# Start-up sequence: issue order of the first input loads and of the small constant set-up instructions on the Activation and SP queues

A Trainium2 kernel in Tile, reviewed for correctness before it was run.

## The reference

~~~python
import jax, jax.numpy as jnp
from jax import lax
import numpy as np
D_MODEL = 2048
BATCH = 1
SEQ = 256
DEPTH = 2
N_EVEN = (DEPTH + 1) // 2
N_ODD = DEPTH // 2
RMS_EPS = 1e-6
NEG_BIG = -1e30
MLSTM_WIDTH = D_MODEL // 2
MLSTM_HEADS = 4
MLSTM_DV = MLSTM_WIDTH // MLSTM_HEADS
MLSTM_DK = MLSTM_DV // 2
MLSTM_CHUNK = 64
F_BIAS_INIT = 3.0
RNN_WIDTH = D_MODEL // 2
RNN_BLOCKS = 8
RNN_BLOCK = RNN_WIDTH // RNN_BLOCKS
CONV_WIDTH = 4
CONV_LEFT = 2
RGLRU_C = 8.0
IN_SIZES = (MLSTM_HEADS * MLSTM_DK,
            MLSTM_HEADS * MLSTM_DK,
            MLSTM_WIDTH,
            MLSTM_WIDTH,
            4 * MLSTM_HEADS,
            RNN_WIDTH,
            RNN_WIDTH)
IN_SPLITS = tuple(sum(IN_SIZES[:i + 1]) for i in range(len(IN_SIZES) - 1))
D_IN = sum(IN_SIZES)
ATTN_HEADS = 16
ATTN_DH = D_MODEL // ATTN_HEADS
DILATED_PATTERNS = ((128, 1), (512, 4), (2048, 16))
ATTN_BLOCK = 64
ALIBI_MAX_BIAS = 8.0
D_FF = ((8 * D_MODEL + 3 * 256 - 1) // (3 * 256)) * 256
kernel_name = 'hybrid_mlstm_rglru_dilated_encoder'
def rmsnorm(x, g):
    xf = x.astype(jnp.float32)
    y = xf * lax.rsqrt(jnp.mean(jnp.square(xf), axis=-1, keepdims=True) + RMS_EPS)
    return (y * g.astype(jnp.float32)).astype(x.dtype)
def mlstm_chunkwise(q, k, v, log_i, log_f):
    B, H, S, dk = q.shape
    dv = v.shape[-1]
    L = MLSTM_CHUNK
    nc = S // L
    def to_chunks(a):
        return jnp.moveaxis(a.reshape(a.shape[:2] + (nc, L) + a.shape[3:]), 2, 0)
    xs = tuple(to_chunks(a) for a in (q, k, v, log_i, log_f))
    lower = jnp.tril(jnp.ones((L, L), dtype=bool))
    def step(carry, chunk):
        C, n, m = carry
        qj, kj, vj, ij, fj = chunk
        b = jnp.cumsum(fj, axis=-1)
        D = b[..., :, None] - b[..., None, :] + ij[..., None, :]
        D = jnp.where(lower, D, NEG_BIG)
        inter = b + m[..., None]
        m_out = jnp.maximum(inter, jnp.max(D, axis=-1))
        w_intra = jnp.exp(D - m_out[..., None])
        w_inter = jnp.exp(inter - m_out)
        s = jnp.einsum('bhld,bhsd->bhls', qj, kj) * w_intra
        num = (jnp.einsum('bhls,bhsv->bhlv', s, vj)
               + w_inter[..., None] * jnp.einsum('bhvd,bhld->bhlv', C, qj))
        den = jnp.sum(s, axis=-1) + w_inter * jnp.einsum('bhd,bhld->bhl', n, qj)
        h = num / jnp.maximum(jnp.abs(den), jnp.exp(-m_out))[..., None]
        bL = b[..., -1]
        src = bL[..., None] - b + ij
        m_new = jnp.maximum(bL + m, jnp.max(src, axis=-1))
        w_src = jnp.exp(src - m_new[..., None])
        decay = jnp.exp(bL + m - m_new)
        C_new = decay[..., None, None] * C + jnp.einsum('bhl,bhlv,bhld->bhvd', w_src, vj, kj)
        n_new = decay[..., None] * n + jnp.einsum('bhl,bhld->bhd', w_src, kj)
        return (C_new, n_new, m_new), h
    init = (jnp.zeros((B, H, dv, dk), jnp.float32),
            jnp.zeros((B, H, dk), jnp.float32),
            jnp.full((B, H), NEG_BIG, jnp.float32))
    _, hc = lax.scan(step, init, xs)
    return jnp.moveaxis(hc, 0, 2).reshape(B, H, S, dv)
def bidirectional_mlstm(q, k, v, gates):
    g = jnp.transpose(gates, (2, 0, 3, 1))
    fwd = mlstm_chunkwise(q, k, v, g[0], jax.nn.log_sigmoid(g[1]))
    flip = lambda a: jnp.flip(a, axis=2)
    bwd = flip(mlstm_chunkwise(flip(q), flip(k), flip(v), flip(g[2]),
                               flip(jax.nn.log_sigmoid(g[3]))))
    return fwd + bwd
def centred_depthwise_conv(x, w, b):
    S = x.shape[1]
    xp = jnp.pad(x, ((0, 0), (CONV_LEFT, CONV_WIDTH - 1 - CONV_LEFT), (0, 0)))
    return sum(xp[:, j:j + S, :] * w[j] for j in range(CONV_WIDTH)) + b
def rglru_scan(x, w_a, b_a, w_x, b_x, lam, reverse):
    B, S, _ = x.shape
    xf = x.astype(jnp.float32)
    xb = xf.reshape(B, S, RNN_BLOCKS, RNN_BLOCK)
    pre_a = jnp.einsum('bsni,nij->bsnj', xb, w_a.astype(jnp.float32)).reshape(B, S, RNN_WIDTH)
    pre_x = jnp.einsum('bsni,nij->bsnj', xb, w_x.astype(jnp.float32)).reshape(B, S, RNN_WIDTH)
    r = jax.nn.sigmoid(pre_a + b_a.astype(jnp.float32))
    i = jax.nn.sigmoid(pre_x + b_x.astype(jnp.float32))
    log_a = -RGLRU_C * r * jax.nn.softplus(-lam.astype(jnp.float32))
    a = jnp.exp(log_a)
    u = jnp.sqrt(-jnp.expm1(2.0 * log_a)) * (i * xf)
    def combine(left, right):
        a_l, u_l = left
        a_r, u_r = right
        return a_l * a_r, a_r * u_l + u_r
    _, h = lax.associative_scan(combine, (a, u), axis=1, reverse=reverse)
    return h
def even_mixer(h, w_in, gate_b, conv_w, conv_b, rg_wa, rg_ba, rg_wx, rg_bx, rg_lam,
               head_g, w_out):
    B, S, _ = h.shape
    z = h @ w_in
    q, k, v, o, g, xr, gr = jnp.split(z, IN_SPLITS, axis=-1)
    heads = lambda a, d: jnp.transpose(a.reshape(B, S, MLSTM_HEADS, d), (0, 2, 1, 3)).astype(jnp.float32)
    qh = heads(q, MLSTM_DK) * (MLSTM_DK ** -0.5)
    kh = heads(k, MLSTM_DK)
    vh = heads(v, MLSTM_DV)
    gates = (g.astype(jnp.float32) + gate_b.astype(jnp.float32)).reshape(B, S, 4, MLSTM_HEADS)
    hm = bidirectional_mlstm(qh, kh, vh, gates)
    hm = hm * lax.rsqrt(jnp.mean(jnp.square(hm), axis=-1, keepdims=True) + RMS_EPS)
    hm = jnp.transpose(hm, (0, 2, 1, 3)).reshape(B, S, MLSTM_WIDTH) * head_g.astype(jnp.float32)
    y_a = hm * jax.nn.sigmoid(o.astype(jnp.float32))
    xc = centred_depthwise_conv(xr, conv_w, conv_b)
    hr = (rglru_scan(xc, rg_wa[0], rg_ba[0], rg_wx[0], rg_bx[0], rg_lam[0], False)
          + rglru_scan(xc, rg_wa[1], rg_ba[1], rg_wx[1], rg_bx[1], rg_lam[1], True))
    y_b = hr * jax.nn.gelu(gr.astype(jnp.float32))
    y = jnp.concatenate([y_a, y_b], axis=-1).astype(h.dtype)
    return y @ w_out
def dilated_branch(q, k, v, dil, half, slopes):
    B, S, H, dh = q.shape
    sp = S // dil
    nb = -(-sp // ATTN_BLOCK)
    sq = nb * ATTN_BLOCK
    kw = ATTN_BLOCK + 2 * half
    def by_residue(a):
        return jnp.transpose(a.reshape(B, sp, dil, H, dh), (0, 2, 3, 1, 4))
    qr = jnp.pad(by_residue(q), ((0, 0), (0, 0), (0, 0), (0, sq - sp), (0, 0)))
    kv_pad = ((0, 0), (0, 0), (0, 0), (half, half + sq - sp), (0, 0))
    kr = jnp.pad(by_residue(k), kv_pad)
    vr = jnp.pad(by_residue(v), kv_pad)
    idx = jnp.arange(nb)[:, None] * ATTN_BLOCK + jnp.arange(kw)[None, :]
    kb = kr[:, :, :, idx, :]
    vb = vr[:, :, :, idx, :]
    qb = qr.reshape(B, dil, H, nb, ATTN_BLOCK, dh)
    qpos = jnp.arange(sq).reshape(nb, ATTN_BLOCK)
    kpos = idx - half
    rel = kpos[:, None, :] - qpos[:, :, None]
    valid = (jnp.abs(rel) <= half) & (kpos[:, None, :] >= 0) & (kpos[:, None, :] < sp)
    penalty = slopes[:, None, None, None] * (jnp.abs(rel) * dil).astype(jnp.float32)
    s = jnp.einsum('bdhnqc,bdhnkc->bdhnqk', qb.astype(jnp.float32), kb.astype(jnp.float32)) - penalty
    s = jnp.where(valid, s, NEG_BIG)
    m = jnp.max(s, axis=-1, keepdims=True)
    p = jnp.exp(s - m)
    denom = jnp.sum(p, axis=-1)
    o = jnp.einsum('bdhnqk,bdhnkc->bdhnqc', p, vb.astype(jnp.float32)) / denom[..., None]
    lse = m[..., 0] + jnp.log(denom)
    o = o.reshape(B, dil, H, sq, dh)[:, :, :, :sp]
    lse = lse.reshape(B, dil, H, sq)[:, :, :, :sp]
    o = jnp.transpose(o, (0, 3, 1, 2, 4)).reshape(B, S, H, dh)
    lse = jnp.transpose(lse, (0, 3, 1, 2)).reshape(B, S, H)
    return o, lse
def dilated_attention(h, w_qkv, w_o):
    B, S, _ = h.shape
    qkv = (h @ w_qkv).reshape(B, S, 3, ATTN_HEADS, ATTN_DH)
    q = qkv[:, :, 0] * (ATTN_DH ** -0.5)
    k = qkv[:, :, 1]
    v = qkv[:, :, 2]
    slopes = jnp.exp2(-ALIBI_MAX_BIAS * jnp.arange(1, ATTN_HEADS + 1, dtype=jnp.float32) / ATTN_HEADS)
    outs, lses = [], []
    for window, dil in DILATED_PATTERNS:
        o_g, lse_g = dilated_branch(q, k, v, dil, window // (2 * dil), slopes)
        outs.append(o_g)
        lses.append(lse_g)
    wts = jax.nn.softmax(jnp.stack(lses, axis=0), axis=0)
    o = jnp.sum(wts[..., None] * jnp.stack(outs, axis=0), axis=0)
    return o.reshape(B, S, D_MODEL).astype(h.dtype) @ w_o
def swiglu(h, w1, w3, w2):
    return (jax.nn.silu(h @ w1) * (h @ w3)) @ w2
def setup_inputs(seed: int = 0) -> dict:
    key = jax.random.key(seed)
    ks = jax.random.split(key, 24)
    f32 = jnp.float32
    nrm = lambda k, shape, scale: scale * jax.random.normal(k, shape, f32)
    gain = lambda k, shape: 1.0 + nrm(k, shape, 0.02)
    gate_offset = jnp.repeat(jnp.array([0.0, F_BIAS_INIT, 0.0, F_BIAS_INIT], f32), MLSTM_HEADS)
    u = jax.random.uniform(ks[10], (N_EVEN, 2, RNN_WIDTH), f32, minval=0.9, maxval=0.999)
    a0 = u ** (1.0 / RGLRU_C)
    lam = jnp.log(a0) - jnp.log1p(-a0)
    return {
        'x': nrm(ks[0], (BATCH, SEQ, D_MODEL), 1.0),
        'e_norm': gain(ks[1], (N_EVEN, D_MODEL)),
        'e_w_in': nrm(ks[2], (N_EVEN, D_MODEL, D_IN), D_MODEL ** -0.5),
        'e_gate_b': gate_offset + nrm(ks[3], (N_EVEN, 4 * MLSTM_HEADS), 0.5),
        'e_conv_w': nrm(ks[4], (N_EVEN, CONV_WIDTH, RNN_WIDTH), 0.5),
        'e_conv_b': nrm(ks[5], (N_EVEN, RNN_WIDTH), 0.02),
        'e_rg_wa': nrm(ks[6], (N_EVEN, 2, RNN_BLOCKS, RNN_BLOCK, RNN_BLOCK), RNN_BLOCK ** -0.5),
        'e_rg_ba': nrm(ks[7], (N_EVEN, 2, RNN_WIDTH), 0.02),
        'e_rg_wx': nrm(ks[8], (N_EVEN, 2, RNN_BLOCKS, RNN_BLOCK, RNN_BLOCK), RNN_BLOCK ** -0.5),
        'e_rg_bx': nrm(ks[9], (N_EVEN, 2, RNN_WIDTH), 0.02),
        'e_rg_lam': lam,
        'e_head_g': gain(ks[11], (N_EVEN, MLSTM_WIDTH)),
        'e_w_out': nrm(ks[12], (N_EVEN, D_MODEL, D_MODEL), D_MODEL ** -0.5),
        'o_norm': gain(ks[13], (N_ODD, D_MODEL)),
        'o_w_qkv': nrm(ks[14], (N_ODD, D_MODEL, 3 * D_MODEL), D_MODEL ** -0.5),
        'o_w_o': nrm(ks[15], (N_ODD, D_MODEL, D_MODEL), D_MODEL ** -0.5),
        'f_norm': gain(ks[16], (DEPTH, D_MODEL)),
        'f_w1': nrm(ks[17], (DEPTH, D_MODEL, D_FF), D_MODEL ** -0.5),
        'f_w3': nrm(ks[18], (DEPTH, D_MODEL, D_FF), D_MODEL ** -0.5),
        'f_w2': nrm(ks[19], (DEPTH, D_FF, D_MODEL), D_FF ** -0.5),
        'final_norm': gain(ks[20], (D_MODEL,)),
    }
def reference(x, e_norm, e_w_in, e_gate_b, e_conv_w, e_conv_b, e_rg_wa, e_rg_ba, e_rg_wx,
              e_rg_bx, e_rg_lam, e_head_g, e_w_out, o_norm, o_w_qkv, o_w_o, f_norm, f_w1,
              f_w3, f_w2, final_norm):
    for l in range(DEPTH):
        if l % 2 == 0:
            e = l // 2
            h = rmsnorm(x, e_norm[e])
            x = x + even_mixer(h, e_w_in[e], e_gate_b[e], e_conv_w[e], e_conv_b[e], e_rg_wa[e],
                               e_rg_ba[e], e_rg_wx[e], e_rg_bx[e], e_rg_lam[e], e_head_g[e],
                               e_w_out[e]).astype(x.dtype)
        else:
            o = l // 2
            h = rmsnorm(x, o_norm[o])
            x = x + dilated_attention(h, o_w_qkv[o], o_w_o[o]).astype(x.dtype)
        h = rmsnorm(x, f_norm[l])
        x = x + swiglu(h, f_w1[l], f_w3[l], f_w2[l]).astype(x.dtype)
    return rmsnorm(x, final_norm)
_drawn_inputs = setup_inputs
def setup_inputs(seed=0):
    import zlib
    import numpy as np
    out = dict(_drawn_inputs(seed))
    spreads = {}
    factors = {'e_rg_ba': 8.0,
     'e_rg_bx': 8.0,
     'e_head_g': 6.744,
     'o_norm': 7.309,
     'f_norm': 3.014,
     'final_norm': 2.882}
    for name, (base, spread) in spreads.items():
        noise = np.random.default_rng([zlib.crc32(name.encode()), seed]).standard_normal(out[name].shape)
        drawn = base * np.exp(spread * noise) if base else spread * noise
        out[name] = __import__('jax').numpy.asarray(drawn.astype(out[name].dtype))
    for name, factor in factors.items():
        out[name] = (out[name] * factor).astype(out[name].dtype)
    return out
~~~

## The kernel before

This version passed the check below.

Parts that the change does not touch are left out, as marked.

~~~python
from contextlib import ExitStack
import numpy as np
import concourse.bass as bass
import concourse.tile as tile
from concourse import mybir
from concourse._compat import with_exitstack
F32 = mybir.dt.float32
F32R = mybir.dt.float32r
AF = mybir.ActivationFunctionType
ALU = mybir.AluOpType
PSUM = bass.MemoryType.PSUM
D = 2048
S = 256
P = 128
KB = D // P
CW = 512
NCD = D // CW
MH = 4
DK = 128
DV = 256
RB = 8
AH = 16
DH = 128
UPS = ((0, 3), (3, 6), (6, 9), (9, 11))
SEVEN = (1, 2, 3)
EPS = 1e-6
BIG = 1e30
G_E, G_F0, G_O, G_F1 = 0, 16, 32, 48
C_W, C_B = 64, 96
C_BA, C_BX, C_LAM, C_HG = 104, 120, 136, 152
C_N = 160
RAW_BUFS = 3
SPLIT_BUFS = 4
AHEAD = 3
SLOTS = 8
SLOT = 2112
EV_BUFS = 10
M4_BUFS = 6
CONC = 3
LAG = 1
WARM = 9
RS0 = 9
ORDER = "v0 x0 x1 q0 v1 q1 o0 o1 g0 g1"
class Chunk:
    def __init__(self, evac):
        self.acc = None
        self.ext = None
        self.small = False
        self.at_once = getattr(evac, "at_once", False)
        self.evac = evac
@with_exitstack
def trunk_kernel(ctx: ExitStack, tc: tile.TileContext, a, out):
    nc = tc.nc
    V, A, PE, GP, SP = nc.vector, nc.scalar, nc.tensor, nc.gpsimd, nc.sync
    const = ctx.enter_context(tc.tile_pool(name="const", bufs=1))
    rawp = ctx.enter_context(tc.tile_pool(name="rawp", bufs=RAW_BUFS))
    whp = ctx.enter_context(tc.tile_pool(name="whp", bufs=SPLIT_BUFS))
    wlp = ctx.enter_context(tc.tile_pool(name="wlp", bufs=SPLIT_BUFS))
    evp = ctx.enter_context(tc.tile_pool(name="evp", bufs=EV_BUFS))
    s8p = ctx.enter_context(tc.tile_pool(name="s8p", bufs=SLOTS))
    m4p = ctx.enter_context(tc.tile_pool(name="m4p", bufs=M4_BUFS))
    rbp = ctx.enter_context(tc.tile_pool(name="rbp", bufs=2))
    smp = ctx.enter_context(tc.tile_pool(name="smp", bufs=6))
    accp = ctx.enter_context(tc.tile_pool(name="accp", bufs=4, space=PSUM))
    tpp = ctx.enter_context(tc.tile_pool(name="tpp", bufs=2, space=PSUM))
    mxp = ctx.enter_context(tc.tile_pool(name="mxp", bufs=2, space=PSUM))
    ctx.enter_context(tc.manual_schedule())
    def slot(shape, dt=F32, name="s8", off=0):
        t = s8p.tile([P, SLOT], dt, tag="s8", name=name)
        n = int(np.prod(shape))
        v = t[:, off:off + n]
        if len(shape) == 1:
            return v
        pat = {2: "p (a b) -> p a b", 3: "p (a b c) -> p a b c", 4: "p (a b c d) -> p a b c d"}[len(shape)]
        return v.rearrange(pat, **dict(zip("abcd"[1:], shape[1:])))
    def m4(shape, name="m4", dt=F32):
        t = m4p.tile([P, 1024], dt, tag="m4", name=name)
        n = int(np.prod(shape))
        return t[:, :n].rearrange("p (a b) -> p a b", b=shape[1])
    def ev(name="ev"):
        return evp.tile([P, CW], F32, tag="ev", name=name)
    def tp(name="tp"):
        return tpp.tile([P, 2, 256], F32, tag="tp", name=name)
    def mx(name="mx"):
        return mxp.tile([P, CW], F32, tag="mx", name=name)
    held = {"mx": False}
    def lag():
        for _ in range(LAG):
            yield
    def take():
        while held["mx"]:
            yield
        held["mx"] = True
    def give():
        held["mx"] = False
    def sm(n, name="sm"):
        t = smp.tile([P, 32], F32, tag="sm", name=name)
        return t[:, :n]
    def bcast(ap_dram, n):
        return bass.AP(tensor=ap_dram.tensor, offset=ap_dram.offset, ap=[[0, P], [1, n]])
    gbias = const.tile([P, 16], F32, name="gbias")
    half = const.tile([P, 16], F32, name="half")
    cpk = const.tile([P, 192], F32, name="cpk")[:, :C_N]
    cst = const.tile([P, 3, P], F32, name="cst")
    ehr = const.tile([MH, MH, P], F32R, name="ehr")
    ident, upper, lower = cst[:, 0, :], cst[:, 1, :], cst[:, 2, :]
    ones = const.tile([P, P], F32, name="ones")
    xT = const.tile([P, KB, 2, S], F32R, name="xT")
    hgh = const.tile([P, 16], F32, name="hgh")[:, :RB]
    def transpose(o, i, n=P):
        PE.transpose(o, i, ident[:n, :n])
    def power(dst, src, n):
        GP.tensor_tensor(dst, src, half[:, :n], op=ALU.pow)
    items = []
    steps = []
    x_in = {}
    def load_xT(k0, n, q=SP):
        i, r = divmod(k0, 8)
        if i not in x_in:
            x_in[i] = slot((8, S), name="xin")
        q.dma_start(x_in[i][:, r:r + n, :], a["xT"][:, k0:k0 + n, :])
    def use_xT(kb):
        src = x_in[kb // 8][:, kb % 8, :]
        g = cpk[:, G_E + kb:G_E + kb + 1]
        A.mul(xT[:, kb, 0, :], src, g)
        V.scalar_tensor_tensor(
            xT[:, kb, 1, :], src, g, xT[:, kb, 0, :].bitcast(F32), op0=ALU.mult, op1=ALU.subtract
        )
    def wload(src, n):
        def load(t):
            if n == 0:
                A.dma_start(cpk, a["cpk"])
            if n < 4:
                m = 2 if n else 1
                for k in range(0, 4, m):
                    load_xT(4 * n + k, m, SP if n else A)
                    SP.dma_start(t[:, k:k + m, :], src[:, k:k + m, :])
                return
            SP.dma_start(t, src)
        return load
    loaded = {}
    pos = {"load": 0, "split": 0}
    def emit_load():
        i = pos["load"]
        if i < len(items):
            t = rawp.tile([P, 4, CW], F32, tag="raw", name="raw")
            items[i](t)
            loaded[i] = t
            pos["load"] += 1
    splits = {}
    sums = {}
    def weight_sums(it):
        w = loaded[it]
        b11, b12, b21, b22 = (w[:, i::2, 256 * j:256 * j + 256] for i in range(2) for j in range(2))
        t1, t2, t4 = ts = [ev("ws").rearrange("p (a b) -> p a b", a=2) for _ in range(3)]
        V.tensor_tensor(t1, b12, b11, op=ALU.subtract)
        V.tensor_tensor(b12, b22, b12, op=ALU.subtract)
        V.tensor_tensor(t2, b22, t1, op=ALU.subtract)
        V.tensor_tensor(t4, b21, t2, op=ALU.subtract)
        sums[it] = []
        for t in ts:
            f = m4((4, 256), "wf", F32R).rearrange("p (i a) b -> p i a b", i=2)
            A.copy(f[:, 0], t)
            V.tensor_tensor(f[:, 1], t, f[:, 0].bitcast(F32), op=ALU.subtract)
            sums[it].append(f)
    def emit_split(s):
        st = steps[s]
        it = st["item"]
        if st["seven"] and st["half"] == 0:
            weight_sums(it)
        raw = loaded[it][:, 2 * st["half"]:2 * st["half"] + 2, :]
        hi = whp.tile([P, 2, CW], F32R, tag="wh", name="wh")
        lo = wlp.tile([P, 2, CW], F32R, tag="wl", name="wl")
        for k in (0, 1) if s < 2 else (slice(0, 2),):
            if s < 2:
                use_xT(2 * s + k)
            elif s < KB // 2:
                use_xT(2 * s)
                use_xT(2 * s + 1)
            A.copy(hi[:, k], raw[:, k])
            V.tensor_tensor(lo[:, k], raw[:, k], hi[:, k].bitcast(F32), op=ALU.subtract)
        splits[s] = (hi, lo)
        if st["seven"]:
            splits[s] = (hi, lo, [t[:, :, st["half"]] for t in sums[it]])
            if st["last_half"]:
                sums.pop(it)
        if st["last_half"]:
            loaded.pop(it)
            emit_load()
    def add_unit(src, ch, kb0, first, last, act, seven=None):
        items.append(wload(src, len(items)))
        it = len(items) - 1
        for h in range(2):
            steps.append({
                "item": it, "half": h, "last_half": h == 1, "ch": ch, "kb": kb0 + 2 * h, "act": act,
                "first": first and h == 0, "last": last and h == 1, "wide": False, "before": None, "seven": seven,
            })
    def add_chunk(src, n_kg, act, evac, kgs=None):
        ch = Chunk(evac)
        for j, kg in enumerate(kgs or range(n_kg)):
            add_unit(src[kg], ch, 4 * kg, j == 0, j == n_kg - 1, act)
        return ch
    def add_blocks(units):
        for i in range(0, len(units), 2):
            pair = []
            for src, act, evac in units[i:i + 2]:
                items.append(wload(src, len(items)))
                pair.append((len(items) - 1, Chunk(evac), act))
            for h in range(2):
                for it, ch, act in pair:
                    steps.append({
                        "item": it, "half": h, "last_half": h == 1, "ch": ch, "kb": 8 * h, "act": act,
                        "first": h == 0, "last": h == 1, "wide": True, "before": None, "seven": None,
                    })
    urgent, queue, active = [], [], []
    def advance(lst):
        for g in list(lst):
            try:
                next(g)
            except StopIteration:
                lst.remove(g)
    def run_tasks():
        advance(urgent)
        while queue and len(active) < CONC:
            active.append(queue.pop(0))
        advance(active)
    flags = set()
    def until(flag):
        n = 0
        while flag not in flags:
            run_tasks()
            n += 1
            assert n < 10000, flag
    def narrow(st, hi, lo, toks):
        for part in range(2):
            for j in range(2):
                x2 = st["act"](st["kb"] + j)
                for t in toks:
                    xh, xl = (x2[:, i, t * P:(t + 1) * P] for i in range(2))
                    acc = st["ch"].acc[t]
                    if part == 0:
                        PE.matmul(acc, xh, hi[:, j, :], start=st["first"] and j == 0, stop=False)
                        PE.matmul(acc, xl, hi[:, j, :], start=False, stop=False)
                    else:
                        PE.matmul(acc, xh, lo[:, j, :], start=False, stop=st["last"] and j == 1)
    def seven_products(st, hi, lo, ts):
        ch = st["ch"]
        a1, a2 = (st["act"](st["kb"] + j) for j in range(2))
        sf = st["seven"](st["kb"])
        if ch.ext is None:
            ch.ext = [accp.tile([P, CW], F32, tag="acc", name="ext") for _ in range(2)]
            ch.opened = set()
        (c0, c1), (e0, e1) = ch.acc, ch.ext
        def a(x, t):
            return x[:, 0, t * P:(t + 1) * P], x[:, 1, t * P:(t + 1) * P]
        def sa(k):
            return sf[:, k, 0, :], sf[:, k, 1, :]
        def b(j, n):
            return hi[:, j, n * 256:n * 256 + 256], lo[:, j, n * 256:n * 256 + 256]
        def tb(k):
            return ts[k][:, 0, :], ts[k][:, 1, :]
        todo = [
            (a(a1, 0), b(0, 0), e0, 0), (sa(0), tb(0), e0, 1), (sa(1), tb(1), e1, 0), (sa(2), b(0, 1), e1, 1),
            (a(a2, 0), b(1, 0), c0, 0), (sa(3), b(1, 1), c0, 1), (a(a2, 1), tb(2), c1, 0),
        ]
        for (xh, xl), (wh, wl), dst, n in todo:
# ... lines 267 to 273 left out
    def emit_step(s):
# ... lines 275 to 283 left out
        if ch.acc is None:
            if ch.small:
                ch.acc = [mx("acc") for _ in range(2)]
            else:
                ch.acc = [accp.tile([P, CW], F32, tag="acc", name="acc") for _ in range(1 if st["wide"] else 2)]
# ... lines 289 to 296 left out
        elif st["seven"]:
            seven_products(st, hi, lo, *ts)
        else:
            narrow(st, hi, lo, (0, 1))
        run_tasks()
# ... lines 302 to 309 left out
    def split2(dst, src):
        A.copy(dst[:, 0, :], src)
        V.tensor_tensor(dst[:, 1, :], src, dst[:, 0, :].bitcast(F32), op=ALU.subtract)
    def join(acc, dst):
        A.copy(dst, acc[:, S:])
        V.tensor_tensor(dst, acc[:, :S], dst, op=ALU.add)
    def rstd_rows(r):
# ... lines 317 to 323 left out
        for t in range(2):
            PE.matmul(ps[:, t * P:(t + 1) * P], ones, dg[:, t * P:(t + 1) * P], start=True, stop=True)
        yield
        rb = rbp.tile([P, S], F32, tag="rb", name="rb")
# ... lines 328 to 330 left out
    def norm_evac(n, gains, ssq, xt, last=False):
        def gen(ch):
# ... lines 333 to 340 left out
            if last:
# ... lines 342 to 344 left out
                if n == NCD - 2:
                    cur["part"] = const.tile([P, 2], F32, name="ssq_part")
# ... lines 347 to 365 left out
            if n == NCD - 1:
                r = const.tile([P, 2], F32, name=f"rstd{gains}")
# ... lines 368 to 459 left out
    def gr_block(b):
        def gen(ch):
# ... lines 462 to 479 left out
            yield
            A.copy(yt[:, :, 0, :], t)
            yield
            V.tensor_tensor(yt[:, :, 1, :], t, yt[:, :, 0, :].bitcast(F32), op=ALU.subtract)
# ... lines 484 to 488 left out
    def gates_task():
        rg["hb"] = const.tile([P, 32], F32, name="hb")
# ... lines 491 to 494 left out
        while pos["split"] < 9:
            yield
        A.copy(wgs[:, :, :16], wg)
        V.tensor_tensor(wgs[:, :, 16:32], wg, wgs[:, :, :16].bitcast(F32), op=ALU.subtract)
        while pos["split"] < 12:
# ... lines 500 to 506 left out
        grow = e[:32, :S]
        A.copy(e[:32, S:], ps[:32, S:])
        V.tensor_tensor(grow, ps[:32, :S], e[:32, S:], op=ALU.add)
        give()
# ... lines 511 to 518 left out
        gp = gt[:, :64].rearrange("p (t c j) -> p t c j", t=2, c=2)
        A.copy(gs, gp[:, :, 1, :])
        V.tensor_tensor(gs, gp[:, :, 0, :], gs, op=ALU.add)
        give()
        while "rstd_e" not in flags:
            yield
        g = const.tile([P, 2, 16], F32, name="gates")
        for t in range(2):
            V.scalar_tensor_tensor(g[:, t, :], gs[:, t, :], cur["rstd"][:, t:t + 1], gbias, op0=ALU.mult, op1=ALU.add)
        z = const.tile([P, 32], F32, name="lsz")
        V.tensor_copy(z[:, :16].rearrange("p (t j) -> p t j", t=2), g[:, :, 8:16])
        V.tensor_copy(z[:, 16:], cpk[:, C_LAM:C_LAM + 16])
        az = const.tile([P, 32], F32, name="lsa")
        V.scalar_tensor_tensor(az, z, -1.0, z, op0=ALU.mult, op1=ALU.max)
        A.activation(az, az, AF.Exp, scale=-1.0)
        A.activation(az, az, AF.Ln, bias=ones[:, 0:1])
        V.scalar_tensor_tensor(az, z, 0.0, az, op0=ALU.min, op1=ALU.subtract)
        rg["hc"] = const.tile([P, 16], F32, name="hc")
        rg["nhc"] = const.tile([P, 16], F32, name="nhc")
# ... lines 538 to 545 left out
        F = fp[:, :16].rearrange("p (t j) -> p t j", t=2)
        fw, bw = slice(0, 4), slice(4, 8)
        PE.matmul(F[:, 0, fw], upper, ls[:, 0, fw], start=True, stop=True)
        PE.matmul(F[:, 1, fw], ones, ls[:, 0, fw], start=True, stop=False)
        PE.matmul(F[:, 1, fw], upper, ls[:, 1, fw], start=False, stop=True)
        PE.matmul(F[:, 1, bw], lower, ls[:, 1, bw], start=True, stop=True)
        PE.matmul(F[:, 0, bw], ones, ls[:, 1, bw], start=True, stop=False)
        PE.matmul(F[:, 0, bw], lower, ls[:, 0, bw], start=False, stop=True)
        yield
        Fs = const.tile([P, 2, 8], F32, name="Fs")
        V.tensor_copy(Fs, F)
        give()
        nB = const.tile([P, 2, 8], F32, name="nB")
# ... lines 559 to 568 left out
        rows = ev("nBrows")[:4, :].rearrange("p (d s) -> p d s", d=2)
        A.copy(rows, rp[:4, :].rearrange("p (d s) -> p d s", d=2))
        give()
        nM = ev("nMrows")[:4, :].rearrange("p (d s) -> p d s", d=2)
# ... lines 573 to 577 left out
        nMf = nM.rearrange("p d s -> p (d s)")
        A.copy(nMs[:, 0, :], nMf)
        V.tensor_tensor(nMs[:, 1, :], nMf, nMs[:, 0, :].bitcast(F32), op=ALU.subtract)
        ml["nM"] = nMs
# ... lines 582 to 590 left out
        em = const.tile([P, 2, 8], F32, name="em")
# ... lines 592 to 597 left out
    def qk_block(i, h):
        def gen(ch):
# ... lines 600 to 606 left out
            V.scalar_tensor_tensor(
                dst, dst, 1.0 if i else DK ** -0.5, cur["rB"], op0=ALU.mult, op1=ALU.mult
            )
            flags.add(f"qk{h}_{i}")
# ... lines 611 to 632 left out
    def ml_head(h):
# ... lines 634 to 650 left out
        for d, m in ((0, upper), (1, lower)):
            V.tensor_tensor(
                q6[:, 3 * d:3 * d + 3:2, :], p4[:, 0::3, :], m[:, None, :].to_broadcast([P, 2, P]), op=ALU.mult
            )
            A.copy(q6[:, 3 * d + 1, :], p4[:, 1 + d, :])
        w = w6.rearrange("p a b -> p (a b)")
        def args(o, n, d, t0, s):
# ... lines 658 to 673 left out
        if h == 0:
            ml["ss"] = const.tile([P, 2, MH], F32, name="mss")
            ml["h"] = slot((2, MH, DV), name="hacc")
        for d in range(2):
            for t in range(2):
# ... lines 679 to 694 left out
                if d == 0:
                    A.mul(hd, num[:, :DV], r[:, 1:2])
                else:
                    V.scalar_tensor_tensor(hd, num[:, :DV], r[:, 1:2], hd, op0=ALU.mult, op1=ALU.add)
                give()
# ... lines 700 to 741 left out
    def o_chunk(c):
        def gen(ch):
            if c == 0:
                ml["go"] = slot((2, 1024), name="go")
                ml["ro"] = const.tile([P, 2], F32, name="ro")
# ... lines 747 to 766 left out
    def att_qk(i, h):
        def gen(ch):
# ... lines 769 to 778 left out
            ch.acc = None
            V.scalar_tensor_tensor(t, t, 1.0 if i else -(DH ** -0.5), cur["rB"], op0=ALU.mult, op1=ALU.mult)
            split2(at["qk", h][:, 2 * i:2 * i + 2, :], t)
            if i == 1:
# ... lines 783 to 847 left out
            ks = slice(k * S, (k + 1) * S)
            mm3(po[:, :S], (v[:, 0, k, hs], v[:, 1, k, hs]), (pv[:, 0, ks], pv[:, 1, ks]), k == 0, k == 1)
        yield
        split2(at["o", h // 4][:, h % 4], po[:, :S])
        give()
        flags.add(f"ao{h}")
        yield
    def act_o(kb):
        until(f"ao{kb}")
        return at["o", kb // 4][:, kb % 4]
    def ffn(l, gains, nxt):
        st = {}
        act = act_norm(gains)
        def up1(c):
            def gen(ch):
                while f"rstd{gains}" not in flags:
                    yield
                es = [ev("up") for t in range(2)]
                if ch.ext:
                    (c0, c1), (e0, e1) = ch.acc, ch.ext
                    l_, r_ = slice(0, 256), slice(256, CW)
                    x0, x1 = es
                    u2 = ev("u2")[:, l_]
                    A.copy(x0, e0)
                    V.tensor_tensor(u2, e1[:, l_], x0[:, l_], op=ALU.add)
                    V.tensor_tensor(x1[:, l_], e1[:, r_], u2, op=ALU.add)
                    V.tensor_tensor(x1[:, r_], x1[:, l_], x0[:, r_], op=ALU.add)
                    V.tensor_tensor(x0[:, r_], x0[:, r_], u2, op=ALU.add)
                    V.tensor_tensor(x0, c0, x0, op=ALU.add)
                    V.tensor_tensor(x1, c1, x1, op=ALU.add)
                for t in range(2):
                    A.activation(es[t], es[t] if ch.ext else ch.acc[t], AF.Silu, scale=cur["rstd"][:, t:t + 1])
                ch.acc = ch.ext = None
                st["e", c] = es
                flags.add(f"up{l}_{c}")
                yield
            return gen
        def up3(c):
            def gen(ch):
                while f"up{l}_{c}" not in flags:
                    yield
                es = st.pop(("e", c))
                for t in range(2):
                    V.scalar_tensor_tensor(
                        es[t], ch.acc[t], cur["rstd"][:, t:t + 1], es[t], op0=ALU.mult, op1=ALU.mult
                    )
                ch.acc = None
                yield
                yield from lag()
                h = st["h", c] = slot((4, 2, S), F32R, name="hT")
                pss = [tp("hTp") for _ in range(2)]
                for p, ps in enumerate(pss):
                    for k in range(2):
                        f0 = (2 * p + k) * P
                        for t in range(2):
                            transpose(ps[:, k, t * P:(t + 1) * P], es[t][:, f0:f0 + P])
                for p, ps in enumerate(pss):
                    A.copy(h[:, 2 * p:2 * p + 2, 0, :], ps)
                    V.tensor_tensor(
                        h[:, 2 * p:2 * p + 2, 1, :], ps, h[:, 2 * p:2 * p + 2, 0, :].bitcast(F32), op=ALU.subtract
                    )
                    for k in range(2):
                        flags.add(f"h{l}_{4 * c + 2 * p + k}")
                    yield
            return gen
        def act_h(kb):
            until(f"h{l}_{kb}")
            return st["h", kb // 4][:, kb % 4]
        sf = {}
        def act_sums():
            for g in SEVEN:
                while f"xT{gains}_{g}" not in flags:
                    yield
                two = slot((2, 4, 2, P), F32R, "sf", off=56)
                for j, kb in enumerate((4 * g, 4 * g + 2)):
                    f = two[:, j]
                    v = ev("sa")
                    x = xT[:, kb:kb + 2].bitcast(F32)
                    vv = v.rearrange("p (j t) -> p j t", j=2)
                    V.tensor_tensor(vv, x[:, :, 0, :], x[:, :, 1, :], op=ALU.add)
                    a11, a21, a12, a22 = (vv[:, j, t * P:(t + 1) * P] for j in range(2) for t in range(2))
                    w = ev("sb").rearrange("p (k t) -> p k t", k=4)
                    yield
                    V.tensor_tensor(w[:, 0], a21, a22, op=ALU.add)
                    V.tensor_tensor(w[:, 2], a11, a21, op=ALU.subtract)
                    yield
                    V.tensor_tensor(w[:, 1], w[:, 0], a11, op=ALU.subtract)
                    V.tensor_tensor(w[:, 3], a12, w[:, 1], op=ALU.subtract)
                    yield
                    A.copy(f[:, :, 0, :], w)
                    yield
                    V.tensor_tensor(f[:, :, 1, :], w, f[:, :, 0, :].bitcast(F32), op=ALU.subtract)
                    sf[kb] = f
                    flags.add(f"sf{l}_{kb}")
                    yield
        def seven(kb):
            until(f"sf{l}_{kb}")
            return sf[kb]
        at_first = len(steps)
        for hidx, (c0, c1) in enumerate(UPS):
            for c in range(c0, c1):
                chs = Chunk(up1(c)), Chunk(up3(c))
                chs[1].small = True
                for g in range(4):
                    add_unit(a["w1"][l, c][g], chs[0], 4 * g, g == 0, g == 3, act,
                             seven if c and g in SEVEN else None)
                    add_unit(a["w3"][l, c][g], chs[1], 4 * g, g == 0, g == 3, act)
            last = hidx == len(UPS) - 1
            if last:
                ssq = const.tile([P, 2, NCD], F32, name=f"ssq{l}")
            chs = []
            for n in range(NCD):
                if not last:
                    def evac(ch, n=n):
                        c_ = (n % 2) * CW
                        for t in range(2):
                            dst = xt[n // 2][:, t, c_:c_ + CW]
                            V.tensor_tensor(dst, ch.acc[t], dst, op=ALU.add)
                        ch.acc = None
                        yield
                else:
                    evac = norm_evac(n, nxt, ssq, xt, last=nxt < 0)
                chs.append(Chunk(evac))
            for n, kgs in ((0, range(c0, c1 - 1)), (1, range(c0, c1 - 1)), (0, (c1 - 1,)), (1, (c1 - 1,)),
                           (2, range(c0, c1)), (3, range(c0, c1))):
                for kg in kgs:
                    add_unit(a["w2"][l, n][kg], chs[n], 4 * kg, kg == c0, kg == c1 - 1, act_h)
        steps[at_first - 12]["before"] = lambda: queue.append(act_sums())
        return ssq
    V.memset(ones, 1.0)
    A.copy(half[:, :2], ones[:, :2])
    GP.memset(half, -0.5)
    warm = mx("warm")
    for _ in range(WARM):
        PE.matmul(warm[:, :P], ones, ones, start=True, stop=True)
    def more_consts():
        while pos["split"] < 24:
            yield
        V.tensor_scalar(hgh, cpk[:, C_HG:C_HG + RB], 0.5, None, op0=ALU.mult)
        A.copy(ehr.rearrange("p a b -> p (a b)"), cur.pop("ehot"))
    def first_rstd():
        sums = ev("xss")[:, :S]
        while pos["split"] < RS0:
            yield
        for i in range(2):
            x = x_in.pop(i)
            A.square(x, x)
            yield
            for h in (4, 2):
                V.tensor_tensor(x[:, :h, :], x[:, :h, :], x[:, h:2 * h, :], op=ALU.add)
            if i == 0:
                V.tensor_tensor(sums, x[:, 0, :], x[:, 1, :], op=ALU.add)
            else:
                for h in range(2):
                    V.tensor_tensor(sums, sums, x[:, h, :], op=ALU.add)
        yield
        yield from lag()
        yield from take()
        ps = mx("xss")
        for t in range(2):
            PE.matmul(ps[:, t:t + 1], sums[:, t * P:(t + 1) * P], ones[:, 0:1], start=True, stop=True)
        yield
        r = const.tile([P, 2], F32, name="rstd_e")
        V.tensor_scalar(r, ps[:, :2], 1.0 / D, EPS, op0=ALU.mult, op1=ALU.add)
        give()
        power(r, r, 2)
        cur["rstd"] = r
        flags.add("rstd_t")
        yield
        yield from rstd_rows(r)
        flags.add("rstd_e")
    def part(p):
        n = int(p[-1]) if p[-1].isdigit() else 0
        if p[0] == "v":
            add_chunk(a["w_v"][n], 4, act_x, v_chunk(n))
        elif p[0] == "o":
            add_chunk(a["w_og"][n], 4, act_x, o_chunk(n))
        elif p[0] == "x":
            add_blocks([(a["w_xr"][b], act_x, rg_block(b)) for b in range(4 * n, 4 * n + 4)])
        elif p[0] == "q":
            add_blocks([(a["w_qk"][4 * i + h], act_x, qk_block(i, h)) for h in (2 * n, 2 * n + 1) for i in range(2)])
        elif p[0] == "g":
            add_blocks([(a["w_gr"][b], act_x, gr_block(b)) for b in range(4 * n, 4 * n + 4)])
    for p in ORDER.split():
        part(p)
    def out_proj(w, gains, act, name, order):
        ssq = const.tile([P, 2, NCD], F32, name=name)
        chs = [Chunk(norm_evac(n, gains, ssq, xt)) for n in range(NCD)]
        flat = [kg for kgs in order for kg in kgs]
        for kgs in order:
            for n in range(2):
                for kg in kgs:
                    add_unit(w[n, kg], chs[n], 4 * kg, kg == flat[0], kg == flat[-1], act)
        for n in range(2, NCD):
            for kg in range(4):
                add_unit(w[n, kg], chs[n], 4 * kg, kg == 0, kg == 3, act)
    first = len(steps)
    out_proj(a["w_out"], G_F0, act_y, "ssq_o0", ((0, 2), (3,), (1,)))
    steps[first + 8]["before"] = load_x
    ffn(0, G_F0, G_O)
    act = act_norm(G_O)
    for g in range(4):
        add_chunk(a["w_av"][g], 4, act, att_v(g))
        add_blocks([(a["w_aqk"][16 * i + 4 * g + h], act, att_qk(i, 4 * g + h)) for h in range(4) for i in range(2)])
    out_proj(a["w_o"], G_F1, act_o, "ssq_o1", ((0, 1, 2), (3,)))
    ssq = ffn(1, G_F1, -1)
    def load_fg():
        cur["fg"] = slot((D,), name="fg")
        GP.dma_start(cur["fg"], bcast(a["final_norm"], D))
    steps[-16]["before"] = load_fg
    for _ in range(RAW_BUFS):
        emit_load()
    wg = cur["wg"] = m4((KB, 16), "wg")
    SP.dma_start(wg, a["wg"])
    SP.dma_start(cst, a["cst"])
    SP.dma_start(gbias, bcast(a["gate_b"], 16))
    ehot = cur["ehot"] = ev("ehot")[:MH, :]
    SP.dma_start(ehot, a["ehot"].rearrange("p a b -> p (a b)"))
    urgent.append(more_consts())
    urgent.append(first_rstd())
    queue.append(gates_task())
    tail = AHEAD + 1
    for s in range(len(steps) - tail):
        emit_step(s)
    while urgent or active or queue:
        run_tasks()
    for s in range(pos["split"], len(steps)):
        emit_split(s)
    n = NCD - 1
    ch = steps[-1]["ch"]
    ends = [splits.pop(s) for s in range(len(steps) - tail, len(steps))]
    if ch.acc is None:
        ch.acc = [accp.tile([P, CW], F32, tag="acc", name="acc") for _ in range(2)]
    r = const.tile([P, 2], F32, name="rstd_f")
    for t in range(2):
        for st, (hi, lo) in zip(steps[-tail:], ends):
            narrow(st, hi, lo, (t,))
        xs = xt[n // 2][:, t, CW:]
        V.tensor_tensor(xs, ch.acc[t], xs, op=ALU.add)
        A.activation(ev("sqj"), xs, AF.Square, accum_out=ssq[:, t, n:n + 1])
        o = ev("out")
        V.tensor_tensor(o, xs, cur["fg"][:, n * CW:], op=ALU.mult)
        rt = r[:, t:t + 1]
        V.tensor_scalar(rt, ssq[:, t, n:n + 1], cur["part"][:, t:t + 1], 1.0 / D, op0=ALU.add, op1=ALU.mult)
        power(rt, rt, 1)
        rows = slice(t * P, (t + 1) * P)
        V.tensor_scalar(xt[0][:, t, :], xt[0][:, t, :], rt, None, op0=ALU.mult)
        SP.dma_start(out[rows, :2 * CW], xt[0][:, t, :])
        A.mul(xt[1][:, t, :CW], xt[1][:, t, :CW], rt)
        A.dma_start(out[rows, 2 * CW:3 * CW], xt[1][:, t, :CW])
        V.tensor_scalar(o, o, rt, None, op0=ALU.mult)
        SP.dma_start(out[rows, 3 * CW:], o)
def tiled(w):
    k, n = w.shape
    return np.ascontiguousarray(w.reshape(k // 512, 4, P, n // CW, CW).transpose(3, 0, 2, 1, 4))
def blocks(w):
    n = w.shape[1]
    return np.ascontiguousarray(w.reshape(KB, P, n // P, P).transpose(2, 1, 0, 3)).reshape(n // P, P, 4, CW)
def per_partition(v):
    return v.reshape(-1, P).T
def constants():
    i = np.arange(P)
    cst = np.stack([i[:, None] == i, i[:, None] <= i, i[:, None] >= i], 1).astype(np.float32)
    ehot = np.zeros((MH, MH, P), np.float32)
    for h in range(MH):
        ehot[h, h] = 1.0
    d = np.abs(i[:, None] + P - np.arange(384))
    n = (d <= 64).astype(int) + (d % 4 == 0) + (d % 16 == 0)
    slopes = np.exp2(np.float32(-8.0) * np.arange(1, AH + 1, dtype=np.float32) / np.float32(AH))
    pen = slopes[:, None, None] * d.astype(np.float32)
    ab = np.where(n > 0, pen - np.log(np.maximum(n, 1)).astype(np.float32), np.float32(BIG))
    return cst, ehot, np.ascontiguousarray(ab.transpose(1, 0, 2).astype(np.float32))
def arrange(x, e_norm, e_w_in, e_gate_b, e_conv_w, e_conv_b, e_rg_wa, e_rg_ba, e_rg_wx, e_rg_bx,
            e_rg_lam, e_head_g, e_w_out, o_norm, o_w_qkv, o_w_o, f_norm, f_w1, f_w3, f_w2, final_norm):
    c = np.ascontiguousarray
    w = e_w_in[0]
    q, k, v, o, g, xr, gr = np.split(w, np.cumsum([512, 512, 1024, 1024, 16, 1024])[:6], axis=1)
    perm = np.r_[0:4, 8:12, 4:8, 12:16]
    cst, ehot, ab = constants()
    cpk = np.concatenate(
        [per_partition(e_norm[0]), per_partition(f_norm[0]), per_partition(o_norm[0]), per_partition(f_norm[1]),
         e_conv_w[0].reshape(4, RB, P).transpose(2, 1, 0).reshape(P, 32), per_partition(e_conv_b[0]),
         per_partition(e_rg_ba[0].reshape(-1)), per_partition(e_rg_bx[0].reshape(-1)),
         per_partition(e_rg_lam[0].reshape(-1)), per_partition(e_head_g[0])], axis=1)
    rgw = np.stack([e_rg_wa[0], e_rg_wx[0]]).reshape(2, 2, RB // 2, 2, P, P)
    return {
        "xT": c(x[0].T.reshape(KB, P, S).transpose(1, 0, 2)),
        "x": c(x[0].reshape(2, P, D).transpose(1, 0, 2)),
        "w_v": tiled(v), "w_xr": blocks(xr), "w_qk": blocks(np.concatenate([q, k], axis=1)),
        "w_og": tiled(o), "w_gr": blocks(gr),
        "wg": c(g[:, perm].reshape(KB, P, 16).transpose(1, 0, 2)),
        "gate_b": c(e_gate_b[0][perm]),
        "cpk": c(cpk), "cst": cst, "ehot": ehot, "abias": ab,
        "rgw": c(rgw.transpose(2, 4, 0, 1, 3, 5)).reshape(RB // 2, P, 8, P),
        "w_out": tiled(e_w_out[0]),
        "w_av": tiled(o_w_qkv[0][:, 2 * D:]), "w_aqk": blocks(o_w_qkv[0][:, :2 * D]),
        "w_o": tiled(o_w_o[0]),
        "w1": np.stack([tiled(f_w1[l]) for l in range(2)]),
        "w3": np.stack([tiled(f_w3[l]) for l in range(2)]),
        "w2": np.stack([tiled(f_w2[l]) for l in range(2)]),
        "final_norm": c(final_norm),
    }
def kernel(**inputs):
    import concourse.bacc as _bacc
    from concourse.bass_utils import run_bass_kernel_spmd as _run
    arrays = arrange(**{k: np.asarray(v) for k, v in inputs.items()})
    nc = _bacc.Bacc("TRN2", target_bir_lowering=False, num_devices=1)
    maps, aps = {}, {}
    for name, v in arrays.items():
        maps[f"in_{name}"] = v
        aps[name] = nc.dram_tensor(f"in_{name}", v.shape, mybir.dt.from_np(v.dtype), kind="ExternalInput").ap()
    out = nc.dram_tensor("out_0", (S, D), F32, kind="ExternalOutput").ap()
    with tile.TileContext(nc) as tc:
        trunk_kernel(tc, aps, out)
    r = _run(nc, [maps], core_ids=[0])
    return r.results[0]["out_0"].reshape(1, S, D)
~~~

## The change

The change shortens the start of the kernel. Two of the first four single-block loads of `xT` move from the Activation queue to SP, so the Activation engine issues only `cpk` and the first two blocks. The small Activation copy from `ones`, the engine's first compute instruction, moves behind the first weight loads, so that the input DMAs are issued before any table load or wait on that engine.

~~~diff
--- before.py
+++ after.py
@@ -132,9 +132,9 @@
                 A.dma_start(cpk, a["cpk"])
             if n < 4:
                 m = 2 if n else 1
                 for k in range(0, 4, m):
-                    load_xT(4 * n + k, m, SP if n else A)
+                    load_xT(4 * n + k, m, SP if n or k > 1 else A)
                     SP.dma_start(t[:, k:k + m, :], src[:, k:k + m, :])
                 return
             SP.dma_start(t, src)
         return load
@@ -974,9 +974,8 @@
                     add_unit(a["w2"][l, n][kg], chs[n], 4 * kg, kg == c0, kg == c1 - 1, act_h)
         steps[at_first - 12]["before"] = lambda: queue.append(act_sums())
         return ssq
     V.memset(ones, 1.0)
-    A.copy(half[:, :2], ones[:, :2])
     GP.memset(half, -0.5)
     warm = mx("warm")
     for _ in range(WARM):
         PE.matmul(warm[:, :P], ones, ones, start=True, stop=True)
@@ -1056,8 +1055,9 @@
         GP.dma_start(cur["fg"], bcast(a["final_norm"], D))
     steps[-16]["before"] = load_fg
     for _ in range(RAW_BUFS):
         emit_load()
+    A.copy(half[:, :2], ones[:, :2])
     wg = cur["wg"] = m4((KB, 16), "wg")
     SP.dma_start(wg, a["wg"])
     SP.dma_start(cst, a["cst"])
     SP.dma_start(gbias, bcast(a["gate_b"], 16))
~~~

## The check

The check is the build for the chip, then a run in the instruction-level simulator with its race detector on. The run must end, and the outputs must be finite and agree with the reference within bounds. The ways it can end:

A. it passes
B. a data race: two accesses to the same memory (SBUF, PSUM or DRAM) that nothing orders, a PSUM bank conflict among them
C. a semaphore race: a wait that different increments can meet, or an increment or clear that is not ordered with a wait and can change what the wait sees
D. deadlock or hang: instructions wait on each other for ever, whether the build finds the cycle, the simulator stops, or the run times out
E. NaN or inf turns up in an output or on the way
F. wrong values: finite, but they differ from the reference by more than the check allows
G. a read of memory that was never written or still holds another tile's data, or an access out of bounds
H. the build refuses the kernel: no space, an operand or instruction that the hardware rules do not allow, or a check of the builder such as low-precision accumulation
I. the chip stops the program with an error

## The review, before the run

**The tile `half` (least trusted).** Its writers are `GP.memset(half, -0.5)` over 16 columns and `A.copy(half[:, :2], ones[:, :2])` over two. Its reader is `power`: `GP.tensor_tensor(dst, src, half[:, :n], op=ALU.pow)`.

Before the change, the copy came first and the memset overwrote it, so every column held -0.5. The copy's value was a throw-away.

Now the copy is traced after the memset and after `emit_load`. Tile orders the two writes in traced order, and orders later `power` reads after the copy. There is no race, but the settled contents are 1.0 in columns 0 and 1, and -0.5 in columns 2 to 15. No visible line writes `half` again.

**Who reads those columns.** `power(r, r, 2)` in `first_rstd` and `power(rt, rt, 1)` in the tail read only the damaged columns. `norm_evac` builds an `r` of shape [P, 2], and its hidden lines almost certainly call `power(r, r, 2)`. The mLSTM head norm has 8 sums and probably loses its first two columns. Each affected "rstd" becomes mean(x²)+eps instead of its inverse square root.

**Size of the error.**
- First norm: x has unit variance, so the mean square is 1 ± 0.03. The result is off by a few percent and looks harmless.
- After the mixer, `e_head_g` is about 6.74. The y_a half has rms about 6.74 × 0.54 = 3.6, so x has rms about 2.75 and mean square about 7.5. The factor is 7.5 where 0.37 is wanted.
- First FFN: with gain 3, h is about 62. `Silu(u1) * u3` has rms about 2.7e3, and so has x.
- Attention norm: the factor is about 7e6 and the gain 7.3, so q, k and v are about 1.5e11. Scores near 2e22 still fit fp32 and stay under `BIG`. The softmax is one-hot, and x becomes about 1.5e11.
- Second FFN norm: the factor is about 2e22 and acc about 4.5e11, so acc times `rstd` is about 1e34. In `up3` the product with `es[t]` is about 1e68, beyond fp32's 3.4e38, and gives inf.
- Then the hi/lo split computes inf − inf. This gives NaN, which passes through `w2` into x and the output.

These estimates use only the [P, 2] norms. If the head norm is damaged too, rows 0–127 overflow earlier. A finite result would need x after the mixer to have rms below about 1.5, which the 6.74 gain rules out.

**Moved xT loads.** For n = 0, m is 1. Blocks k = 0 and 1 go through A, and k = 2 and 3 through SP. All four write disjoint rows of `x_in[0]`, allocated once. `use_xT` reads them through tracked dependencies. Every block is still loaded exactly once. Safe.

**`cpk`.** It is still issued from A ahead of the xT blocks, and `use_xT` waits for it through Tile. Safe.

**Deadlock.** The moved copy waits only for `V.memset(ones, 1.0)` and `GP.memset`, both at the head of their queues. No ring of waits forms. The first `emit_split` work on A follows it.

**Slots and PSUM.** No tile is added, and the first writes in tags `raw` and `s8` keep their order. `half` is a `const` tile. The `warm` matmuls read only `ones`. Bank use is unchanged.

**Uninitialised reads.** `ones` is fully written before the copy, and `half` is fully covered by the memset. Safe.

**Build rules.** The instructions are the same as before with the same operands. Loads from SP and A were both already in use.

**Semaphores.** No manual increments or waits exist, and Tile makes them all.

What stays open is only the kind of numeric failure: finite but wrong, or overflowed. The cubic growth at each norm and the squaring in each SwiGLU make overflow far more likely.

Chances: A 2%, B 1%, C 1%, D 1%, E 72%, F 21%, G 1%, H 1%, I 0%.

Forecast: E

## The result

The version produced NaN or inf.

~~~text
NonfiniteError: dt.float32@xres_2648_set:[[2112, 128], [1, 512]]_acted has 9112 nonfinite elements, 13.90380859375%
~~~

## The repair

A later version passed the same check. Against the failing version:

~~~diff
--- before.py
+++ after.py
@@ -969,19 +969,18 @@
                     evac = norm_evac(n, nxt, ssq, xt, last=nxt < 0)
                 chs.append(Chunk(evac))
             for n, kgs in ((0, range(c0, c1 - 1)), (1, range(c0, c1 - 1)), (0, (c1 - 1,)), (1, (c1 - 1,)),
                            (2, range(c0, c1)), (3, range(c0, c1))):
                 for kg in kgs:
                     add_unit(a["w2"][l, n][kg], chs[n], 4 * kg, kg == c0, kg == c1 - 1, act_h)
         steps[at_first - 12]["before"] = lambda: queue.append(act_sums())
         return ssq
     V.memset(ones, 1.0)
-    GP.memset(half, -0.5)
     warm = mx("warm")
     for _ in range(WARM):
         PE.matmul(warm[:, :P], ones, ones, start=True, stop=True)
     def more_consts():
         while pos["split"] < 24:
             yield
         V.tensor_scalar(hgh, cpk[:, C_HG:C_HG + RB], 0.5, None, op0=ALU.mult)
         A.copy(ehr.rearrange("p a b -> p (a b)"), cur.pop("ehot"))
     def first_rstd():
@@ -1051,18 +1050,19 @@
     out_proj(a["w_o"], G_F1, act_o, "ssq_o1", ((0, 1, 2), (3,)))
     ssq = ffn(1, G_F1, -1)
     def load_fg():
         cur["fg"] = slot((D,), name="fg")
         GP.dma_start(cur["fg"], bcast(a["final_norm"], D))
     steps[-16]["before"] = load_fg
     for _ in range(RAW_BUFS):
         emit_load()
     A.copy(half[:, :2], ones[:, :2])
+    GP.memset(half, -0.5)
     wg = cur["wg"] = m4((KB, 16), "wg")
     SP.dma_start(wg, a["wg"])
     SP.dma_start(cst, a["cst"])
     SP.dma_start(gbias, bcast(a["gate_b"], 16))
     ehot = cur["ehot"] = ev("ehot")[:MH, :]
     SP.dma_start(ehot, a["ehot"].rearrange("p a b -> p (a b)"))
     urgent.append(more_consts())
     urgent.append(first_rstd())
     queue.append(gates_task())
~~~

## Which parts matter

Each of these was run through the same check:

- only the part of the repair at lines 978 to 978 (from `GP.memset(half, -0.5)`) of the failing version: read memory that it had not written, or went out of bounds ("RuntimeError: Attempt to read data for sbuf tensor half_94 (id: 7) accessed memory that's partially uninitialized")
- only the part of the repair at lines 1060 to 1060 (from `wg = cur["wg"] = m4((KB, 16), "wg")`) of the failing version: passed the check

## Why

**The fault.** The tile `half` holds the exponent that `power` uses for the inverse square roots. `power` runs `GP.tensor_tensor(dst, src, half[:, :n], op=ALU.pow)`, so it needs -0.5 in each column.

In the passing version `A.copy(half[:, :2], ones[:, :2])` came first and `GP.memset(half, -0.5)` then overwrote all 16 columns. The change moved the copy below the `emit_load` loop and left the memset where it was. The copy now writes last. Tile keeps the two overlapping writes in traced order, so the result is settled and no race exists: columns 0 and 1 hold 1.0, columns 2 to 15 hold -0.5.

**From there to the message.** `power(r, r, 2)` in `first_rstd` reads exactly those two columns. What is called `rstd` becomes mean(x²) + eps, where its inverse square root is wanted.

The first norm hides this, because x has unit variance and both values are near 1. Later norms do not. A row of rms r leaves such a norm with rms near r³ times the gain. SwiGLU then roughly squares it, so magnitudes run away over the layers.

The message names `xres` with access `[[2112, 128], [1, 512]]`. The stride 2112 is `SLOT`, and the shape is that of a residual slice such as `xt[n // 2][:, t, CW:]`. Of 65,536 elements, 9112 are nonfinite. That is not a multiple of 512, so more than whole token rows is involved. Inf or NaN carried through the `w2` contraction would spoil every column of a row. Scattered elements fit an elementwise overflow better, such as the `AF.Square` seen in the tail, which exceeds fp32 once |x| passes about 1.8e19. The suffix `_acted` may point the same way. This is an inference.

**The repair.** It puts `GP.memset(half, -0.5)` directly after the copy. The later write again covers all 16 columns, and every `power` call gets -0.5. That addition alone passed the check, so it is the whole cure. It restores the right values and does not merely quiet the checker.

Deleting the early memset is only tidying. Alone it makes things worse: `half` then has two written columns, and the run stopped with "accessed memory that's partially uninitialized". `power` always starts at column 0, and the printed calls use n of 1 and 2. That message therefore suggests a call with n above 2 in the left-out lines. In the failing version such a call would have had exponent 1.0 in its first two columns as well.

The move of two `xT` blocks from the Activation queue to SP is unchanged in the repaired version, which passed, so it has no part in the failure. The later place of the copy also stays. What matters for this fault is its order against the memset.

**Not settled.** The evidence does not show which residual update failed, which tokens overflowed, or whether the wide `power` call is the mLSTM head norm. Dropping the copy while keeping the early memset should also leave -0.5 everywhere; not run.

## On a chip

The fault would do harm on a chip too: the two writes are ordered, so `half` would hold 1.0 in two columns there as well, and the norms would scale by the mean square until the values overflow. This rests on the code; no chip run is shown.

## The review in hindsight

The review named the cause and the letter. The deciding step was to compare the order of the two writes to `half` before and after the change and write down the final contents: "1.0 in columns 0 and 1, and -0.5 in columns 2 to 15". It then listed the readers and followed the magnitudes layer by layer, which separated overflow from finite wrong values. Clearing the moved loads, `cpk` and the slots was also right, since all of that survives in the repaired version.

Its account of where the overflow happens is weaker. It has `up3` produce inf in the second FFN, with NaN then passing "through `w2` into x". The tool instead named a residual slice with 9112 bad elements, not a whole number of 512-column rows, which does not look like NaN spread by a contraction.

The estimate used one typical rms for all tokens and only the [P, 2] norms. The review did note that earlier overflow was possible "If the head norm is damaged too". The run that removed the early memset supports a wider `power` call that would be damaged. The review also did not consider the squaring for the sum of squares, which overflows at about 1.8e19, well before the residual itself does.

## What to carry to other kernels

When a set-up instruction is moved, list every other write to the same tile and work out the final contents in the new order. For a throw-away write, check that a later write still covers every column of it that is read, and comes before those reads. Writes that are ordered, but in the wrong order, leave wrong values without a race report. When removing a seemingly redundant initialisation, check the widest read of the tile: here deleting the early memset alone left columns unwritten and the run stopped.
